# A change to a kernel

A Trainium2 kernel in Tile for eight cores. Each change is traced through the code before it is run; then its result is given, and at the end why.

## The inputs

From the reference program:

~~~python
D_MODEL = 1024
BATCH = 1
SEQ = 2048
DEPTH = 1
N_BRANCH = 4
BRANCH_W = D_MODEL // 2
DN_HEADS = 4
DN_DK = BRANCH_W // DN_HEADS
DN_DV = BRANCH_W // DN_HEADS
DN_CHUNK = 64
CONV_W = 4
GM_GROUPS = 4
GM_CH = BRANCH_W // GM_GROUPS
GM_CHUNK = 128
SW_HEADS = 8
SW_KV_HEADS = 2
SW_HD = BRANCH_W // SW_HEADS
SW_WINDOW = 128
SW_BLOCK = 128
MEM_LEN = 256
XM_HEADS = 4
XM_HD = BRANCH_W // XM_HEADS
EPS = 1e-6
NEG_INF = -1e30
IN_SPLITS = [
    3 * BRANCH_W,
    BRANCH_W,
    DN_HEADS,
    DN_HEADS,
    2 * BRANCH_W,
    BRANCH_W,
    SW_HEADS * SW_HD,
    SW_KV_HEADS * SW_HD,
    SW_KV_HEADS * SW_HD,
    BRANCH_W,
    XM_HEADS * XM_HD,
    BRANCH_W,
    N_BRANCH * D_MODEL,
]
D_IN = sum(IN_SPLITS)
kernel_name = "hybrid_parallel_gated_deltanet_gmlp_swa_memory"
_drawn_inputs = setup_float32
def setup_float32(seed: int = 0) -> dict:
    key = jax.random.key(0)
    ks = jax.random.split(key, 20)
    f32 = jnp.float32
    nrm = lambda k, shape, scale: jax.random.normal(k, shape, f32) * scale
    dt = jnp.exp(jax.random.uniform(ks[8], (DEPTH, DN_HEADS), f32,
                                    math.log(1e-3), math.log(1e-1)))
    return {
        "x": nrm(ks[0], (BATCH, SEQ, D_MODEL), 1.0),
        "mem": nrm(ks[1], (BATCH, MEM_LEN, D_MODEL), 1.0),
        "norm_pre": 1.0 + nrm(ks[2], (DEPTH, D_MODEL), 0.1),
        "norm_post": 1.0 + nrm(ks[3], (DEPTH, D_MODEL), 0.1),
        "norm_mem": 1.0 + nrm(ks[4], (DEPTH, D_MODEL), 0.1),
        "w_in": nrm(ks[5], (DEPTH, D_MODEL, D_IN), D_MODEL ** -0.5),
        "conv_w": nrm(ks[6], (DEPTH, CONV_W, 3 * BRANCH_W), CONV_W ** -0.5),
        "a_log": jnp.log(jax.random.uniform(ks[7], (DEPTH, DN_HEADS), f32, 1.0, 16.0)),
        "dt_bias": dt + jnp.log(-jnp.expm1(-dt)),
        "dn_norm": 1.0 + nrm(ks[9], (DEPTH, DN_DV), 0.1),
        "gm_norm": 1.0 + nrm(ks[10], (DEPTH, BRANCH_W), 0.1),
        "spatial_w": nrm(ks[11], (DEPTH, GM_GROUPS, GM_CHUNK, GM_CHUNK), GM_CHUNK ** -0.5),
        "spatial_b": 1.0 + nrm(ks[12], (DEPTH, GM_GROUPS, GM_CHUNK), 0.1),
        "sinks": nrm(ks[13], (DEPTH, SW_HEADS), 1.0),
        "w_mem_kv": nrm(ks[14], (DEPTH, D_MODEL, 2 * BRANCH_W), D_MODEL ** -0.5),
        "w_up": nrm(ks[15], (DEPTH, N_BRANCH, BRANCH_W, D_MODEL), BRANCH_W ** -0.5),
        "w_out": nrm(ks[16], (DEPTH, D_MODEL, D_MODEL), D_MODEL ** -0.5),
    }
def setup_float32(seed=0):
    import zlib
    import numpy as np
    out = dict(_drawn_inputs(seed))
    spreads = {}
    factors = {'norm_mem': 6.586, 'sinks': 64.0, 'dn_norm': 3.648, 'gm_norm': 8.0, 'spatial_b': 6.146}
    for name, (base, spread) in spreads.items():
        noise = np.random.default_rng([zlib.crc32(name.encode()), seed]).standard_normal(out[name].shape)
        drawn = base * np.exp(spread * noise) if base else spread * noise
        out[name] = __import__('jax').numpy.asarray(drawn.astype(out[name].dtype))
    for name, factor in factors.items():
        out[name] = (out[name] * factor).astype(out[name].dtype)
    return out
def setup_inputs():
    return {k: jnp.asarray(v).astype(jnp.bfloat16) for k, v in setup_float32(0).items()}
~~~

## The kernel

This version passes the check below. Parts that the changes do not touch are left out, as marked.

~~~python
from contextlib import ExitStack
import ml_dtypes
import numpy as np
import concourse.bass as bass
from concourse import mybir
from concourse.kernels.custom_comms.operand import get_peer_info
from concourse.libnrt import PhysicalAddress, logical_to_physical_core_id
F32 = mybir.dt.float32
BF = mybir.dt.bfloat16
U8 = mybir.dt.uint8
ALU = mybir.AluOpType
ACT = mybir.ActivationFunctionType
AX = mybir.AxisListType
EPS = 1e-6
NEG = -1e30
RG = [list(range(8))]
G0 = 5896
def input_shard_spec():
    eight = ("core_a", "core_b", "hbm")
    return {"w_mem_kv": (None, None, "hbm"), "mem": (None, ("core_a", "core_b"), None), "x": (None, eight, None)}
def _constants():
    p = np.arange(128)
# ... lines 23 to 29 left out
    first = np.concatenate([np.full((128, 128), NEG), cur], axis=1)
# ... lines 31 to 44 left out
def kernel(tc, ins, outs):
    nc = tc.nc
    out = outs[0]
    V, S, G, T, SY = nc.vector, nc.scalar, nc.gpsimd, nc.tensor, nc.sync
# ... lines 49 to 56 left out
    PS = bass.MemoryType.PSUM
    es = ExitStack()
    with es:
        es.enter_context(tc.manual_schedule())
        cst = es.enter_context(tc.tile_pool(name="cst", bufs=1))
        wp = es.enter_context(tc.tile_pool(name="wp", bufs=6))
        act = es.enter_context(tc.tile_pool(name="act", bufs=1))
        tmp = es.enter_context(tc.tile_pool(name="tmp", bufs=2))
        pp = es.enter_context(tc.tile_pool(name="pp", bufs=1, space=PS))
        def mmb(name, shape=(128, 512), dt=F32):
            return pp.tile(list(shape), dt, name=name, tag="mm", bufs=3)
        def dnb(name, shape=(128, 512), dt=F32):
            return pp.tile(list(shape), dt, name=name, tag="dn", bufs=3)
        def axb(name, shape=(128, 512), dt=F32):
            return pp.tile(list(shape), dt, name=name, tag="ax", bufs=2)
        def t2k(name, shape, dt=BF):
            return tmp.tile(list(shape), dt, name=name, tag="t2k", bufs=5)
        hal = cst.tile([128, 9, 24], BF, name="hal")
        G.memset(hal[:, 0, :], 0.0)
        att = es.enter_context(tc.tile_pool(name="att", bufs=1))
        kvh = att.tile([128, 9, 256], BF, name="kvh", tag="kvh")
# ... lines 78 to 80 left out
        warm = cst.tile([128, 512], BF, name="warm")
        V.memset(warm[:], 0.0)
        S.preload_act_table_set("natural_log_exp_and_others")
        cb = cst.tile([128, 640], BF, name="cb")
        rows = cst.tile([73, 128], BF, name="rows")
        gpr = cst.tile([8, 128], BF, name="gpr")
        S.dma_start(out=cb[:, 0:128], in_=cb_d[:, 0:128])
        dtb = cst.tile([128, 4], BF, name="dtb")
        alog = cst.tile([128, 4], BF, name="alog")
        S.dma_start(out=gpr[:], in_=ins["norm_pre"][0].rearrange("(k p) -> k p", p=128))
        ident, upper, decay = cb[:, 0:128], cb[:, 128:256], cb[:, 256:384]
        ers = ExitStack()
        early = ers.enter_context(tc.tile_pool(name="early", bufs=1))
        xt = early.tile([128, 2, 1024], BF, name="xt")
        def load(w, c0, n=512):
            for hf in range(2):
                SY.dma_start(out=w[:, hf * 4:hf * 4 + 4, :], in_=w_in[:, hf * 4:hf * 4 + 4, c0:c0 + n])
        def slab(c0, n=512):
            w = wp.tile([128, 8, n], BF, name="wslab", tag="w")
            load(w, c0, n)
            return w
        for t in range(2):
            SY.dma_start(out=xt[:, t, :], in_=x[t * 128:t * 128 + 128, :])
        wgu = wp.tile([128, 8, 520], BF, name="wslab", tag="w")
        for c0, c1 in ((0, 264), (264, 520)):
            SY.dma_start(out=wgu[:, :, c0:c1], in_=w_in[:, :, 2048 + c0:2048 + c1])
        SY.dma_start(out=dtb[:], in_=ins["dt_bias"][0:1, :].to_broadcast([128, 4]))
        SY.dma_start(out=alog[:], in_=ins["a_log"][0:1, :].to_broadcast([128, 4]))
        SY.dma_start(out=cb[:, 128:256], in_=cb_d[:, 128:256])
        wgv = slab(2568)
        SY.dma_start(out=rows[0:48, :], in_=ins["conv_w"][0].rearrange("j (t p) -> (j t) p", p=128))
        SY.dma_start(out=rows[56:64, :], in_=ins["norm_mem"][0].rearrange("(k p) -> k p", p=128))
        SY.dma_start(out=rows[65:73, :], in_=ins["norm_post"][0].rearrange("(k p) -> k p", p=128))
        SY.dma_start(out=rows[64:65, :], in_=ins["dn_norm"][0:1, :])
        SY.dma_start(out=rows[48:56, :], in_=ins["norm_pre"][0].rearrange("(k p) -> k p", p=128))
        wkv = slab(4104, 256)
        pidg = G.partition_id()
        onesb = cst.tile([128, 128], BF, name="onesb")
        G.memset(onesb[:], 1.0)
        one1 = cst.tile([128, 1], BF, name="one1")
        G.memset(one1[:], 1.0)
        kz = att.tile([128, 2, 2, 384], BF, name="kz")
# ... lines 123 to 126 left out
        def flush(everything=False):
            work = late[:] + pend[:]
            late.clear()
            pend.clear()
            for f in work:
                f()
            if everything and (late or pend):
                flush(True)
        cnt = {'b': 0, 's': 0, 'r': 0}
        def bulk():
            cnt['b'] += 1
            flush()
            return next(fill, None) is not None
        def step():
            cnt['s'] += 1 if second or third else 0
            for g in (second, third):
                if g and next(g[0], None) is None:
                    g.clear()
        def run(chain, pace=(1,)):
            for r, n in enumerate(chain):
                step()
                for _ in range(pace[r % len(pace)] if n is None else n):
                    bulk()
        wps = dnb("wps")
        for _ in range(8):
            T.matmul(wps[:], lhsT=warm[:, 0:128], rhs=warm[:], start=True, stop=True)
        ss = act.tile([128, 2, 2], F32, name="ss")
        rr = act.tile([128, 2], F32, name="rr")
        dg = act.tile([128, 128], BF, name="dg")
        hT = act.tile([128, 8, 260], BF, name="hT")
        pv = cst.tile([128, 73], F32, name="pv")
        convf = pv[:, 0:48].rearrange("p (j t) -> p j t", j=4)
        gpf = cst.tile([128, 8], F32, name="gpf")
        gmf, dnn = pv[:, 56:64], pv[:, 64:65]
        def xsum(t):
            junk = t2k("junk", (128, 1024))
            S.activation(out=junk[:, 0:512], in_=xt[:, t, 0:512], func=ACT.Square, accum_out=ss[:, t, 0:1])
            V.scalar_tensor_tensor(out=junk[:, 512:1024], in0=xt[:, t, 512:1024], scalar=1.0, in1=xt[:, t, 512:1024], op0=ALU.mult, op1=ALU.mult, accum_out=ss[:, t, 1:2])
            V.tensor_scalar(out=ss[:, t, 1:2], in0=ss[:, t, 1:2], scalar1=1.0 / 1024, scalar2=EPS, op0=ALU.mult, op1=ALU.add)
        def xrms(t):
            S.activation(out=rr[:, t:t + 1], in_=ss[:, t, 0:1], func=ACT.Ln, scale=1.0 / 1024, bias=ss[:, t, 1:2])
            S.activation(out=rr[:, t:t + 1], in_=rr[:, t:t + 1], func=ACT.Exp, scale=-0.5)
        def dummy(n):
            for _ in range(n):
                T.matmul(wps[:], lhsT=warm[:, 0:128], rhs=warm[:], start=True, stop=True)
        def xscale(t):
            if t == 0:
                V.tensor_scalar_mul(xt[:, t, :], xt[:, t, :], rr[:, t:t + 1])
            else:
                V.tensor_scalar_mul(dg[:], ident, rr[:, t:t + 1])
# ... lines 177 to 202 left out
        hs = act.tile([128, 8, 3], BF, name="hs")
        V.tensor_copy(hs[:], hT[:, :, 257:260])
        dummy(1)
        inc = hc.remote_dma_broadcast_einops(hal[:, 1:9, :], hs[:].rearrange("p k j -> p (k j)"), remote_sem=hc.sems[0], repeat="R p f -> S p R f")
        hc.wait_inc(hc.sems[0], inc, acquire=[hal[:, 1:9, :]])
        G.tensor_copy(hT[:, :, 1:4], hal[:].rearrange("p r f -> p (r f)")[:, bass.ds(pidg * 24, 24)].rearrange("p (k j) -> p k j", j=3))
        def small(name, shape=(128, 2, 4)):
            return act.tile(list(shape), F32, name=name)
# ... lines 211 to 221 left out
        S.activation(out=nea[:], in_=alog[:], func=ACT.Exp)
        V.tensor_scalar_max(beta[:], bap[:, :, 0:4], -80.0)
        S.activation(out=beta[:], in_=beta[:], func=ACT.Exp, scale=-1.0)
        V.tensor_tensor(yv[:], bap[:, :, 4:8], dtb[:].unsqueeze(1).to_broadcast([128, 2, 4]), ALU.add)
        V.scalar_tensor_tensor(out=ay[:], in0=yv[:], scalar=-1.0, in1=yv[:], op0=ALU.mult, op1=ALU.max)
        S.activation(out=ay[:], in_=ay[:], func=ACT.Exp, scale=-1.0)
        S.activation(out=ay[:], in_=ay[:], func=ACT.Ln, bias=1.0)
        V.tensor_scalar_add(beta[:], beta[:], 1.0)
        V.reciprocal(beta[:], beta[:])
        V.scalar_tensor_tensor(out=sp[:], in0=yv[:], scalar=0.0, in1=ay[:], op0=ALU.max, op1=ALU.add)
        V.scalar_tensor_tensor(out=gg[:], in0=sp[:], scalar=-1.0, in1=nea[:].unsqueeze(1).to_broadcast([128, 2, 4]), op0=ALU.mult, op1=ALU.mult)
        wk = wp.tile([128, 8, 512], BF, name="wslab", tag="w")
# ... lines 234 to 236 left out
        zs = {}
        def proj(w, i, evac, box, off=0):
            j = i % 2
            if j == 0:
                box[0] = mmb("psz", (128, 2, 256))
            ps = box[0]
            for k in range(8):
                T.matmul(ps[:, j, :], lhsT=w[:, k, off + i * 128:off + (i + 1) * 128], rhs=hT[:, k, 4:260], start=(k == 0), stop=(k == 7))
            if j == 1:
                pend.append(lambda: evac(i - 1, ps))
        def proj4(c0, evac, w=None, off=0):
            box = [None]
            if w is None:
                w = slab(c0)
            for i in range(4):
                proj(w, i, evac, box, off)
                yield 1
# ... lines 254 to 265 left out
                def evac(t=t, ps=ps):
                    S.activation(out=vn[:, t, :], in_=ps[:], func=ACT.Gelu_apprx_tanh)
                    junk = t2k("junk", (128, 512))
                    V.scalar_tensor_tensor(out=junk[:], in0=vn[:, t, :], scalar=1.0, in1=vn[:, t, :], op0=ALU.mult, op1=ALU.mult, accum_out=vs[:, t:t + 1])
# ... lines 270 to 275 left out
        vn = att.tile([128, 2, 512], BF, name="vn")
        gu = att.tile([128, 4, 256], BF, name="gu")
        vs = act.tile([128, 2], F32, name="vs")
        fill = gmuv()
        bulk()
        for _ in range(5):
# ... lines 282 to 289 left out
        dn = dns.enter_context(tc.tile_pool(name="dn", bufs=1))
        inv = ExitStack()
        dn2 = inv.enter_context(tc.tile_pool(name="dn2", bufs=1))
        gd = act.tile([128, 2, 3, 32], BF, name="gd")
# ... lines 294 to 298 left out
        sel = dn2.tile([96, 8, 128], BF, name="sel")
# ... lines 300 to 302 left out
        Tm = dn2.tile([128, 2, 4, 128], BF, name="Tm")
        TT = dn.tile([128, 2, 4, 128], BF, name="TT")
        for m in (Tm, TT):
            G.tensor_copy(m[:].rearrange("p t h c -> p (t h) c"), ident.unsqueeze(1).to_broadcast([128, 8, 128]))
        Y2 = dn2.tile([128, 2, 4, 128], BF, name="Y2")
        G.memset(Y2[:], 0.0)
        def zproj2(nm, c0):
            z = act.tile([128, 4, 256], BF, name="z" + nm)
            zs[nm] = z
            def evac(i, ps):
                th = t2k("th", (128, 2, 256))
                S.activation(out=th[:], in_=ps[:], func=ACT.Tanh, scale=0.5)
                late.append(lambda: V.scalar_tensor_tensor(out=z[:, i:i + 2, :], in0=th[:], scalar=1.0, in1=ps[:], op0=ALU.add, op1=ALU.mult))
            yield from proj4(c0, evac)
        mall = act.tile([128, 8, 256], BF, name="mall")
        qkv = dn2.tile([128, 12, 256], BF, name="qkv")
        def taps(cacc, ps, ti):
            for j in range(1, 4):
                V.scalar_tensor_tensor(out=cacc, in0=ps[:, j:j + 256], scalar=convf[:, j, ti:ti + 1], in1=cacc, op0=ALU.mult, op1=ALU.add)
        def tap0(cacc, ps, ti):
            S.activation(out=cacc, in_=ps[:, 0:256], func=ACT.Copy, scale=convf[:, 0, ti:ti + 1])
        def convmm(w, i, ps):
            for k in range(8):
                T.matmul(ps[:], lhsT=w[:, k, i * 128:(i + 1) * 128], rhs=hT[:, k, 1:260], start=(k == 0), stop=(k == 7))
# ... lines 327 to 332 left out
                def evac(ps=ps, ti=ti):
                    cacc = t2k("cacc", (128, 256), F32)
                    tap0(cacc[:], ps, ti)
                    def rest():
                        taps(cacc[:], ps, ti)
                        th = t2k("th", (128, 256))
                        S.activation(out=th[:], in_=cacc[:], func=ACT.Tanh)
                        G.tensor_mul(th[:], th[:], cacc[:])
                        G.tensor_add(qkv[:, ti, :], th[:], cacc[:])
                    pend.append(rest)
                evac()
                yield 1
        qsw = att.tile([128, 4, 256], BF, name="qsw")
        qxm = att.tile([128, 4, 256], BF, name="qxm")
        vd = att.tile([128, 3, 2, 64], BF, name="vd")
        gt = act.tile([128, 8, 4, 256], BF, name="gt")
        mT = act.tile([128, 8, 256], BF, name="mT")
        gmn = cst.tile([128, 512], BF, name="gmn")
        bsb = cst.tile([128, 4, 128], BF, name="bsb")
        wsn = cst.tile([128, 4, 128], BF, name="wsn")
        sw0 = cst.tile([128, 256], BF, name="sw0")
        sinks = cst.tile([128, 8], BF, name="sinks")
        sinkf = act.tile([128, 8], F32, name="sinkf")
        gpost = cst.tile([128, 1024], BF, name="gpost")
        def memkv():
            memT = att.tile([128, 8, 64], BF, name="memT", tag="PTm")
            dgm = att.tile([64, 64], BF, name="dgm")
# ... lines 360 to 362 left out
            wm = wp.tile([128, 8, 512], BF, name="wm", tag="w")
# ... lines 364 to 376 left out
            mkv = act.tile([128, 256], BF, name="mkv")
            S.copy(mkv[:], mps[:].rearrange("p i q -> p (i q)"))
            with tc.collective(replica_groups=RG, shared_outs=[mall[:]], sems=1) as cc:
                (recv,) = cc.sems
                inc = cc.remote_dma_broadcast_einops(mall[:], mkv[:], remote_sem=recv, repeat="R p f -> S p R f")
                cc.wait_inc(recv, inc, acquire=[mall[:]])
            yield 1
        def swkv():
# ... lines 385 to 388 left out
            kvs = act.tile([128, 256], BF, name="kvs")
            def ek():
                S.copy(kvs[:, 0:128], ps[:, 128:256])
                for kv in range(2):
                    for par in range(2):
                        S.copy(kz[par * 64:par * 64 + 64, kv, par, 128:384], ps[kv * 64:kv * 64 + 64, :])
# ... lines 395 to 400 left out
            def ev():
                S.copy(kvs[:, 128:256], ps2[:, 1, :])
                inc = hc.remote_dma_broadcast_einops(kvh[:, 1:9, :], kvs[:], remote_sem=hc.sems[1], repeat="R p f -> S p R f")
                hc.wait_inc(hc.sems[1], inc, acquire=[kvh[:, 1:9, :]])
                hcc.__exit__(None, None, None)
                prev = kvh[:].rearrange("p r f -> p (r f)")
                for kv in range(2):
                    for par in range(2):
                        G.tensor_copy(kz[par * 64:par * 64 + 64, kv, par, 0:128], prev[kv * 64:kv * 64 + 64, bass.ds(pidg * 256, 128)])
                S.copy(vd[:, 1:3], ps2[:].rearrange("p t (v c) -> p t v c", v=2))
                G.tensor_copy(vd[:, 0], prev[:, bass.ds(pidg * 256 + 128, 128)].rearrange("p (v c) -> p v c", v=2))
            pend.append(ev)
            yield 1
        def gmlp():
            for c in range(2):
                if c == 0:
                    V.tensor_scalar_mul(bsb[:], bsb[:], 0.5)
                    gub = att.tile([128, 4, 256], BF, name="gub")
# ... lines 419 to 425 left out
            wsT = att.tile([128, 4, 128], BF, name="wsT")
# ... lines 427 to 444 left out
        def gate(n):
            for hf in range(2):
                yield from proj4(G0 + n * 1024 + hf * 512, lambda i, ps: S.activation(out=gt[:, hf * 4 + i:hf * 4 + i + 2, n, :], in_=ps[:], func=ACT.Tanh, scale=0.5))
        def swa():
            V.tensor_copy(sinkf[:], sinks[:])
            rsw = act.tile([128, 2, 8], F32, name="rsw")
            oc = att.tile([128, 2, 8, 64], BF, name="oc")
            PTc = att.tile([128, 2, 2, 4, 2, 128], BF, name="PTc", tag="PTc")
            for t in range(2):
                msk = sw0[:] if t == 0 else cb[:, 384:640]
                for i2 in range(2):
                    lg = att.tile([128, 4, 256], F32, name="lg", tag="lg")
                    mx = tmp.tile([128, 4], F32, name="mx")
                    sm_ = tmp.tile([128, 4], F32, name="sm_")
                    es_ = tmp.tile([128, 4], F32, name="es_")
# ... lines 460 to 472 left out
                    Pm = att.tile([128, 4, 256], BF, name="Pm", tag="Pm", bufs=2)
# ... lines 474 to 501 left out
        def xm():
            mv = att.tile([128, 2, 512], BF, name="mv", tag="kvh")
# ... lines 504 to 514 left out
            PTm = att.tile([128, 2, 4, 256], BF, name="PTm", tag="PTm")
            xsc = 128.0 ** -0.5
            for t in range(2):
                Pm = att.tile([128, 4, 256], BF, name="Pmm", tag="Pm", bufs=2)
                mx = tmp.tile([128, 4], F32, name="mxm")
                sm_ = tmp.tile([128, 4], F32, name="smm")
# ... lines 521 to 555 left out
        def load_up(n):
            wu = wp.tile([128, 4, 1024], BF, name="wup", tag="w")
            SY.dma_start(out=wu[:], in_=ins["w_up"][0, n].rearrange("(c p) d -> p c d", p=128))
            wup[n] = wu
        yb = {1: "b", 2: "c", 3: "m", 0: "a"}
        def up(n, t=None, pool=False, bank=mmb):
            if n not in wup:
                load_up(n)
# ... lines 564 to 592 left out
        def both(a, b, na=1, nb=1):
            live = True
            while live:
                live = False
                for g, m in ((a, na), (b, nb)):
                    for _ in range(m):
                        v = next(g, None)
                        if v is not None:
                            live = True
                            yield v
        def seq(*gs):
            for g in gs:
                yield from g
        def take(g, n):
            for _ in range(n):
                yield next(g)
# ... lines 609 to 654 left out
        def attn():
            sw = swa()
            def rest():
                while "b" not in done:
                    yield 1
                yield from gmlp()
                yield from xm()
            yield from both(sw, rest())
        fill = bulk_stream()
        kacc = dn.tile([128, 4, 256], F32, name="kacc", tag="kacc")
        kth = att.tile([128, 4, 256], BF, name="kth", tag="Pm", bufs=2)
        blk = cst.tile([128, 2, 7, 64], U8, name="blk")
        memt = att.tile([64, 1024], BF, name="memt", tag="PTc")
        ms2 = act.tile([64, 1], F32, name="ms2")
# ... lines 669 to 673 left out
        R = dn2.tile([96, 128], BF, name="R")
# ... lines 675 to 697 left out
        qs = act.tile([128, 4, 256], BF, name="qs")
        aT = act.tile([128, 2, 4, 128], BF, name="aT")
        uw = act.tile([128, 2, 4, 256], BF, name="uw")
        Qt = act.tile([128, 2, 4, 128], BF, name="Qt")
        A0, A0T, A1T, B0 = (act.tile([128, 4, 128], BF, name=n) for n in ("A0", "A0T", "A1T", "B0"))
        xch = act.tile([128, 2, 4, 128], BF, name="xch")
        lk, ff, rk, irk, eg = small("lk"), small("ff"), small("rk"), small("irk"), small("eg")
        bc, nb, dl, kdl = small("bc"), small("nb"), small("dl"), small("kdl")
        def msum():
            junk = t2k("junk", (128, 1024))
            S.activation(out=junk[0:64, :], in_=memt[:], func=ACT.Square, accum_out=ms2[:])
        exs, exc, xs = ExitStack(), ExitStack(), {}
        def chain():
# ... lines 711 to 725 left out
            EB = dn.tile([128, 2, 4, 128], BF, name="EB")
            DD = dn2.tile([128, 2, 4, 128], BF, name="DD")
# ... lines 728 to 746 left out
            DI = dn.tile([128, 2, 4, 128], F32, name="DI", tag="kacc")
# ... lines 748 to 753 left out
            Nn = dn2.tile([128, 2, 4, 128], BF, name="Nn")
# ... lines 755 to 762 left out
            kd = dn.tile([128, 2, 4, 128], BF, name="kd")
            vk = dn.tile([128, 2, 4, 2, 128], BF, name="vk")
            def side():
                bcst = lambda a, t: a[:, t, :].unsqueeze(2).to_broadcast([128, 4, 128])
                for t in range(2):
                    kt = axb("kt", (128, 4, 128), BF)
                    for h in range(4):
                        T.transpose(kt[:, h, :], qkv[:, 4 + h, t * 128:(t + 1) * 128], ident)
# ... lines 771 to 775 left out
                for t in range(2):
                    kt = axb("vt", (128, 4, 128), BF)
                    for h in range(4):
                        T.transpose(kt[:, h, :], qkv[:, 8 + h, t * 128:(t + 1) * 128], ident)
# ... lines 780 to 783 left out
                for t in range(2):
                    ts_ = slice(t * 128, (t + 1) * 128)
                    kq = axb("kq", (128, 4, 128))
                    for h in range(4):
                        T.matmul(kq[:, h, :], lhsT=qkv[:, 4 + h, ts_], rhs=qkv[:, h, ts_], start=True, stop=True)
                    V.tensor_mul(aT[:, t], kq[:], DD[:, t])
                    yield 1
                S.activation(out=qs[:], in_=qkv[:, 0:4, :], func=ACT.Square, scale=0.128)
                G.tensor_mul(EB[:].rearrange("p t h c -> p h t c"), EB[:].rearrange("p t h c -> p h t c"), qkv[:, 0:4, :].rearrange("p h (t c) -> p h t c", t=2))
                yield 1
            sd = side()
            def half(ap, b, which):
                return ap.rearrange("p h (n two b) -> p h n two b", two=2, b=b)[:, :, :, which, :]
            def predicate(dst, src, b, lv, which):
                m = blk[:, which, lv, :].rearrange("p (n b) -> p n b", b=b)
                V.copy_predicated(half(dst, b, which), m.unsqueeze(1).to_broadcast([128, 4, 64 // b, b]), src)
            for lv in range(7):
                b = 1 << lv
                for t in range(2):
                    Yp = dnb("Yp", (128, 4, 64))
                    for h in range(4):
                        T.matmul(Yp[:, h, :], lhsT=Nn[:, t, h, :], rhs=half(Tm[:, t], b, 0)[:, h], start=True, stop=True)
                    Yh = Yp[:].rearrange("p h (n b) -> p h n b", b=b)
                    if lv == 0:
                        predicate(Tm[:, t], Yh, b, lv, 0)
                        predicate(TT[:, t], half(Nn[:, t], b, 1), b, lv, 1)
                    else:
                        S.copy(half(Y2[:, t], b, 0), Yh)
                    if t == 1:
                        next(sd, None)
                    yield None
                if lv == 0:
                    continue
                for t in range(2):
                    Y = Y2[:, t]
                    Z = dnb("Z", (128, 2, 4, 64))
# ... lines 820 to 826 left out
                    yield None
            while next(sd, None) is not None:
                yield None
            inv.close()
            ex = exs.enter_context(tc.tile_pool(name="ex", bufs=1))
            xs["x"] = ex.tile([128, 512 + 8 * 1024], BF, name="xall")
            G.memset(xs["x"][:, 0:512], 0.0)
            xs["cc"] = exc.enter_context(tc.collective(replica_groups=RG, shared_outs=[xs["x"][:, 512:]], sems=1))
            for t in range(2):
                for hp in range(2):
                    up_ = dnb("up_", (128, 2, 256))
                    for j in range(2):
                        h = hp * 2 + j
                        T.matmul(up_[:, j, :], lhsT=TT[:, t, h, :], rhs=vk[:, t, h].rearrange("p a c -> p (a c)"), start=True, stop=True)
                    for j in range(2):
                        S.activation(out=uw[:, t, hp * 2 + j, :], in_=up_[:, j, :], func=ACT.Copy, scale=bc[:, t, hp * 2 + j:hp * 2 + j + 1])
                yield None
            for hp in range(2):
                m0 = dnb("m0", (128, 2, 256))
                for j in range(2):
                    h = hp * 2 + j
                    T.matmul(m0[:, j, :], lhsT=kd[:, 0, h, :], rhs=uw[:, 0, h, :], start=True, stop=True)
                S.copy(B0[:, hp * 2:hp * 2 + 2, :], m0[:, :, 0:128])
                V.tensor_sub(A0[:, hp * 2:hp * 2 + 2, :], DI[:, 0, hp * 2:hp * 2 + 2, :], m0[:, :, 128:256])
            m1 = dnb("m1", (128, 4, 128))
            for h in range(4):
                T.matmul(m1[:, h, :], lhsT=uw[:, 1, h, 128:256], rhs=kd[:, 1, h, :], start=True, stop=True)
            V.tensor_sub(A1T[:], DI[:, 1], m1[:])
            yield 2
            ap_ = dnb("ap_", (128, 4, 128))
            for h in range(4):
                T.matmul(ap_[:, h, :], lhsT=A0[:, h, :], rhs=A1T[:, h, :], start=True, stop=True)
            S.copy(xch[:, 0], ap_[:])
            bp_ = dnb("bp_", (128, 4, 128))
            for h in range(4):
                T.matmul(bp_[:, h, :], lhsT=A1T[:, h, :], rhs=B0[:, h, :], start=True, stop=False)
                T.matmul(bp_[:, h, :], lhsT=kd[:, 1, h, :], rhs=uw[:, 1, h, 0:128], start=False, stop=True)
            S.copy(xch[:, 1], bp_[:])
            for t in range(2):
                aw = dnb("aw", (128, 4, 128))
                for h in range(4):
                    T.matmul(aw[:, h, :], lhsT=uw[:, t, h, 128:256], rhs=aT[:, t, h, :], start=True, stop=True)
                V.tensor_sub(Qt[:, t], EB[:, t], aw[:])
            m1 = dnb("m1", (128, 4, 128))
            for h in range(4):
                T.matmul(m1[:, h, :], lhsT=uw[:, 0, h, 128:256], rhs=kd[:, 0, h, :], start=True, stop=True)
# ... lines 873 to 879 left out
        xall = xs["x"]
        cc = xs["cc"]
        inc = cc.remote_dma_broadcast_einops(xall[:, 512:].rearrange("p (r f) -> p r f", r=8), xch[:].rearrange("p a h c -> p (a h c)"), remote_sem=cc.sems[0], repeat="R p f -> S p R f")
        cc.wait_inc(cc.sems[0], inc, acquire=[xall[:, 512:]])
        exc.close()
        for _ in range(8):
            step()
            bulk()
        Sin = act.tile([128, 2, 512], BF, name="Sin")
        def scan():
            state = lambda j: xall[:, j * 1024:j * 1024 + 512]
            for j in range(1, 7):
                ps = dnb("scn")
                A = xall[:, j * 1024 + 512:j * 1024 + 1024]
                for h in range(4):
# ... lines 895 to 898 left out
            yield None
            ps = dnb("scn1")
            for h in range(4):
                T.matmul(ps[:, h * 128:(h + 1) * 128], lhsT=A0T[:, h, :], rhs=Sin[:, 0, h * 128:(h + 1) * 128], start=True, stop=True)
# ... lines 903 to 911 left out
        load_up(0)
        wo = []
        for hf in range(2):
            wo_ = wp.tile([128, 4, 1024], BF, name="wo", tag="w")
            SY.dma_start(out=wo_[:], in_=ins["w_out"][0].rearrange("(k p) d -> p k d", p=128)[:, hf * 4:hf * 4 + 4, :])
            wo.append(wo_)
        xr = act.tile([128, 1024], BF, name="xr")
        SY.dma_start(out=xr[:], in_=x[0:128, :])
        xr2 = act.tile([128, 2, 512], BF, name="xr2")
        SY.dma_start(out=xr2[:], in_=x[128:256, :].rearrange("(q k) (h c) -> (k h) q c", q=2, h=2))
        S.preload_act_table_set("natural_log_exp_and_others")
        pos = []
        o2s, dgr = [], {}
        r8 = act.tile([128, 2, 4], F32, name="r8")
        def za_(t):
            return zs["a"][:, :, t * 128:(t + 1) * 128]
        def dn_norm(t):
            st = (dnb if t else axb)("st", (128, 4))
            for h in range(4):
                for i, m in enumerate((o2s[t][:, h], qs[:, h, t * 128:(t + 1) * 128])):
                    T.matmul(st[:, h:h + 1], lhsT=m, rhs=one1[:], start=(i == 0), stop=(i == 1))
            r = r8[:, t]
            S.activation(out=r, in_=st[:], func=ACT.Ln, scale=1.0 / 128, bias=EPS + 128 * EPS * EPS)
            S.activation(out=r, in_=r, func=ACT.Exp, scale=-0.5)
            d = t2k("dgr", (128, 4, 128))
            dgr[t] = d
            for h in range(2):
                S.activation(out=d[:, h], in_=ident, func=ACT.Copy, scale=r[:, h:h + 1])
            G.tensor_tensor(d[:, 2:4], ident.unsqueeze(1).to_broadcast([128, 2, 128]), r[:, 2:4].unsqueeze(2).to_broadcast([128, 2, 128]), ALU.mult)
        def dn_scale(t):
            pm = (dnb if t else axb)("pm", (128, 4, 128))
            T.matmul(pm[:].rearrange("p a c -> p (a c)"), lhsT=onesb[:], rhs=dgr[t][:].rearrange("p a c -> p (a c)"), start=True, stop=True)
            V.tensor_mul(za_(t), za_(t), pm[:])
        def dn_out():
            flush()
            for t in range(2):
                ps = dnb("po", (128, 4, 128))
                pos.append(ps)
                for h in range(4):
                    T.matmul(ps[:, h, :], lhsT=uw[:, t, h, 0:128], rhs=aT[:, t, h, :], start=True, stop=False)
                    T.matmul(ps[:, h, :], lhsT=Sin[:, t, h * 128:(h + 1) * 128], rhs=Qt[:, t, h, :], start=False, stop=True)
            for t in range(2):
                o2 = t2k("o2", (128, 4, 128))
                S.activation(out=o2[:], in_=pos[t][:], func=ACT.Square)
                o2s.append(o2)
                V.scalar_tensor_tensor(out=za_(t), in0=pos[t][:], scalar=dnn, in1=za_(t), op0=ALU.mult, op1=ALU.mult)
# ... lines 958 to 967 left out
        flush(True)
        fin = es.enter_context(tc.tile_pool(name="fin", bufs=1))
        every = fin.tile([128, 8, 1024], BF, name="every")
        every2 = fin.tile([128, 2, 8, 512], BF, name="every2")
        res = act.tile([128, 1024], BF, name="res")
        res2 = act.tile([128, 2, 512], BF, name="res2")
        ov = out[0].rearrange("(r t p) d -> t p r d", t=2, p=128)
        ov2 = out[0].rearrange("(r q k) (h c) -> q (k h) r c", q=4, k=64, h=2)
        groups = ((1, 2), (4, 5), (3, 6), (7,))
        cc = es.enter_context(tc.collective(replica_groups=RG, shared_outs=[every[:], every2[:]], sems=12))
        gpT = pv[:, 65:73].rearrange("p (h j) -> p j h", h=2)
        def out_mm():
            po = [axb("pof") for _ in range(2)]
            fs = act.tile([128, 2], F32, name="fs", bufs=2)
            junk = t2k("junk", (128, 1024))
            for kh in range(2):
                for hf in range(2):
                    for k in range(kh * 4, kh * 4 + 4):
                        T.matmul(po[hf][:], lhsT=mT[:, k, 0:128], rhs=wo[k // 4][:, k % 4, hf * 512:(hf + 1) * 512], start=(k == 0), stop=(k == 7))
                    if kh == 1:
                        S.activation(out=junk[:, hf * 512:hf * 512 + 512], in_=po[hf][:], func=ACT.Square, accum_out=fs[:, hf:hf + 1])
                        if hf == 0:
                            S.activation(out=fs[:, 0:1], in_=fs[:, 0:1], func=ACT.Copy, scale=0.25 / 1024, bias=EPS)
            return po, fs
        def out_norm(po, fs):
            S.activation(out=fs[:, 1:2], in_=fs[:, 1:2], func=ACT.Ln, scale=0.25 / 1024, bias=fs[:, 0:1])
            S.activation(out=fs[:, 1:2], in_=fs[:, 1:2], func=ACT.Exp, scale=-0.5, bias=float(np.log(0.5)))
            ro = t2k("ro", (128, 1024))
            a, b = slice(0, 512), slice(512, 1024)
            S.activation(out=ro[:, a], in_=po[0][:], func=ACT.Copy, scale=fs[:, 1:2])
            V.scalar_tensor_tensor(out=ro[:, b], in0=po[1][:], scalar=fs[:, 1:2], in1=gpost[:, b], op0=ALU.mult, op1=ALU.mult)
            V.tensor_mul(ro[:, a], ro[:, a], gpost[:, a])
            V.tensor_add(res[:], ro[:], xr[:])
        def out_piece(q):
            bank = mmb if q else dnb
            sq = t2k("sq", (128, 4, 2, 64, 2))
            oT = t2k("oT", (128, 4, 64, 2))
            fs = act.tile([128, 1], F32, name="fs2", bufs=2)
            for j in range(4):
                if j != 1:
                    ps = bank("poT", (128, 1 if j else 2, 2, 64))
                for h in range(2):
                    d0 = (h * 4 + j) * 128
                    for k in range(8):
                        T.matmul(ps[:, j if j < 2 else 0, h, :], lhsT=wo[k // 4][:, k % 4, d0:d0 + 128], rhs=mT[:, k, 128 + q * 64:192 + q * 64], start=(k == 0), stop=(k == 7))
                if j:
                    js = slice(0 if j == 1 else j, j + 1)
                    n = js.stop - js.start
                    for i in range(n):
                        S.activation(out=sq[:, js.start + i], in_=ps[:, i].unsqueeze(3).to_broadcast([128, 2, 64, 2]), func=ACT.Square)
                    V.tensor_tensor(oT[:, js].rearrange("p j k h -> p j h k"), ps[:], gpT[:, js].unsqueeze(3).to_broadcast([128, n, 2, 64]), ALU.mult)
                yield 1
            ssp = axb("ssp", (128, 1))
            for j in range(4):
                for h in range(2):
                    T.matmul(ssp[:], lhsT=sq[:, j, h].rearrange("p k r -> p (k r)"), rhs=one1[:], start=(j + h == 0), stop=(j == 3 and h == 1))
            tr = axb("tr", (128, 4, 128), BF)
            for j in range(4):
                T.transpose(tr[:, j, :], oT[:, j].rearrange("p k h -> p (k h)"), ident)
            S.activation(out=fs[:], in_=ssp[:], func=ACT.Ln, scale=0.25 / 1024, bias=EPS)
            S.activation(out=fs[:], in_=fs[:], func=ACT.Exp, scale=-0.5, bias=float(np.log(0.5)))
            V.scalar_tensor_tensor(out=res2[:, q, :], in0=tr[:].rearrange("p j c -> p (j c)"), scalar=fs[:], in1=xr2[:, q, :], op0=ALU.mult, op1=ALU.add)
            yield 1
        def deliver(n):
            def store(a, b, st, mine=False):
                sl = slice(a, b, st)
                if n == 0:
                    SY.dma_start(out=ov[0][:, sl, :], in_=res[:].unsqueeze(1) if mine else every[:, sl, :])
                else:
                    src = res2[:, n - 1, :].unsqueeze(1) if mine else every2[:, n - 1, sl, :]
                    SY.dma_start(out=ov2[n + 1][:, sl, :], in_=src)
            for arm in tc.SwitchCoreId([mybir.EngineType.Pool, mybir.EngineType.SP]):
                rank, node = arm.logical % 8, arm.pa.node_id
                first = arm.logical - rank
                root = PhysicalAddress.from_phys(logical_to_physical_core_id(first, node), node_id=node)
                slot = lambda r: every[:, r, :] if n == 0 else every2[:, n - 1, r, :]
                if rank:
                    to = get_peer_info(arm.pa, root)
                    cc.remote_dma(slot(rank), res[:] if n == 0 else res2[:, n - 1, :], remote_sem=cc.sems[n * 4 + [rank in g for g in groups].index(True)], pid=to.peer_pid, routing_id=to.peer_routing_id, dma_engine_mask=to.peer_dma_mask)
                else:
                    if n == 0:
                        cc.wait_entry_barrier(synchronizes=[every[:], every2[:]])
                    store(0, 1, 1, True)
                    for i, g in enumerate(groups):
                        total = 0
                        for r in g:
                            peer = PhysicalAddress.from_phys(logical_to_physical_core_id(first + r, node), node_id=node)
                            total += bin(get_peer_info(peer, arm.pa).peer_dma_mask).count("1")
                        cc.wait_inc(cc.sems[n * 4 + i], total, acquire=[slot(r) for r in g])
                        store(g[0], g[-1] + 1, g[-1] - g[0] if len(g) > 1 else 1)
        fill = seq(up(0, 0), *(up(n, ("p", q), n == 2, mmb if (q * 3 + i) % 2 else dnb) for q in range(2) for i, n in enumerate((2, 3, 0))))
        bulk()
        dn_norm(1)
# ... lines 1061 to 1067 left out
        bulk()
        deliver(0)
        while bulk():
            pass
        flush(True)
        first = out_piece(0)
        second_ = out_piece(1)
        for _ in range(4):
            next(first)
        next(second_)
        next(first)
        next(second_)
        deliver(1)
        for _ in range(3):
            next(second_)
        deliver(2)
~~~

## The check

Each version is built for the chip and then run in the instruction-level simulator with its race detector on. The run must end, and the outputs must be finite and agree with the reference within bounds. A version can fail by a data race, a semaphore race, a deadlock, NaN or inf, wrong values, a read of memory that it has not written, or a refusal by the build. The simulator fills memory that was never written with NaN and refuses most reads of bytes that still belong to an earlier tile. Tile gives a tile its slot at its first write; tiles of one tag take their slots in the order in which the code first writes them, while other ready work may be reordered; a deadlock over slots is found when the kernel is built.

## Change 1, to the kernel above

~~~diff
--- before.py
+++ after.py
@@ -917,6 +917,7 @@
             wo.append(wo_)
         xr = act.tile([128, 1024], BF, name="xr")
         SY.dma_start(out=xr[:], in_=x[0:128, :])
+        PIECE = ((0, 64, 0, slice(0, 128)), (64, 32, 1, slice(0, 64)), (96, 32, 1, slice(64, 128)))
         xr2 = act.tile([128, 2, 512], BF, name="xr2")
         SY.dma_start(out=xr2[:], in_=x[128:256, :].rearrange("(q k) (h c) -> (k h) q c", q=2, h=2))
         S.preload_act_table_set("natural_log_exp_and_others")
@@ -972,9 +973,10 @@
         res = act.tile([128, 1024], BF, name="res")
         res2 = act.tile([128, 2, 512], BF, name="res2")
         ov = out[0].rearrange("(r t p) d -> t p r d", t=2, p=128)
-        ov2 = out[0].rearrange("(r q k) (h c) -> q (k h) r c", q=4, k=64, h=2)
+        tv = out[0].rearrange("(r k) (h c) -> r k h c", r=8, h=2)
+        ov2 = [tv[:, 128 + o:128 + o + n].rearrange("r k h c -> (k h) r c") for o, n, _, _ in PIECE]
         groups = ((1, 2), (4, 5), (3, 6), (7,))
-        cc = es.enter_context(tc.collective(replica_groups=RG, shared_outs=[every[:], every2[:]], sems=12))
+        cc = es.enter_context(tc.collective(replica_groups=RG, shared_outs=[every[:], every2[:]], sems=16))
         gpT = pv[:, 65:73].rearrange("p (h j) -> p j h", h=2)
         def out_mm():
             po = [axb("pof") for _ in range(2)]
@@ -999,51 +1001,53 @@
             V.tensor_mul(ro[:, a], ro[:, a], gpost[:, a])
             V.tensor_add(res[:], ro[:], xr[:])
         def out_piece(q):
-            bank = mmb if q else dnb
-            sq = t2k("sq", (128, 4, 2, 64, 2))
-            oT = t2k("oT", (128, 4, 64, 2))
-            fs = act.tile([128, 1], F32, name="fs2", bufs=2)
+            off, n_, sl_, pt = PIECE[q]
+            bank = mmb if q == 1 else dnb
+            sq = t2k("sq", (128, 4, 2, n_, 2))
+            oT = t2k("oT", (128, 4, n_, 2))
+            fs = act.tile([128, 1], F32, name="fs2", bufs=2)[0:2 * n_]
             for j in range(4):
                 if j != 1:
-                    ps = bank("poT", (128, 1 if j else 2, 2, 64))
+                    ps = bank("poT", (128, 1 if j else 2, 2, n_))
                 for h in range(2):
                     d0 = (h * 4 + j) * 128
                     for k in range(8):
-                        T.matmul(ps[:, j if j < 2 else 0, h, :], lhsT=wo[k // 4][:, k % 4, d0:d0 + 128], rhs=mT[:, k, 128 + q * 64:192 + q * 64], start=(k == 0), stop=(k == 7))
+                        T.matmul(ps[:, j if j < 2 else 0, h, :], lhsT=wo[k // 4][:, k % 4, d0:d0 + 128], rhs=mT[:, k, 128 + off:128 + off + n_], start=(k == 0), stop=(k == 7))
                 if j:
                     js = slice(0 if j == 1 else j, j + 1)
                     n = js.stop - js.start
                     for i in range(n):
-                        S.activation(out=sq[:, js.start + i], in_=ps[:, i].unsqueeze(3).to_broadcast([128, 2, 64, 2]), func=ACT.Square)
-                    V.tensor_tensor(oT[:, js].rearrange("p j k h -> p j h k"), ps[:], gpT[:, js].unsqueeze(3).to_broadcast([128, n, 2, 64]), ALU.mult)
-                yield 1
-            ssp = axb("ssp", (128, 1))
+                        S.activation(out=sq[:, js.start + i], in_=ps[:, i].unsqueeze(3).to_broadcast([128, 2, n_, 2]), func=ACT.Square)
+                    V.tensor_tensor(oT[:, js].rearrange("p j k h -> p j h k"), ps[:], gpT[:, js].unsqueeze(3).to_broadcast([128, n, 2, n_]), ALU.mult)
+                yield 1
+            ssp = axb("ssp", (2 * n_, 1))
             for j in range(4):
                 for h in range(2):
                     T.matmul(ssp[:], lhsT=sq[:, j, h].rearrange("p k r -> p (k r)"), rhs=one1[:], start=(j + h == 0), stop=(j == 3 and h == 1))
-            tr = axb("tr", (128, 4, 128), BF)
+            tr = axb("tr", (2 * n_, 4, 128), BF)
             for j in range(4):
                 T.transpose(tr[:, j, :], oT[:, j].rearrange("p k h -> p (k h)"), ident)
-            S.activation(out=fs[:], in_=ssp[:], func=ACT.Ln, scale=0.25 / 1024, bias=EPS)
-            S.activation(out=fs[:], in_=fs[:], func=ACT.Exp, scale=-0.5, bias=float(np.log(0.5)))
-            V.scalar_tensor_tensor(out=res2[:, q, :], in0=tr[:].rearrange("p j c -> p (j c)"), scalar=fs[:], in1=xr2[:, q, :], op0=ALU.mult, op1=ALU.add)
+            S.activation(out=fs, in_=ssp[:], func=ACT.Ln, scale=0.25 / 1024, bias=EPS)
+            S.activation(out=fs, in_=fs, func=ACT.Exp, scale=-0.5, bias=float(np.log(0.5)))
+            V.scalar_tensor_tensor(out=res2[pt, sl_, :], in0=tr[:].rearrange("p j c -> p (j c)"), scalar=fs, in1=xr2[pt, sl_, :], op0=ALU.mult, op1=ALU.add)
             yield 1
         def deliver(n):
+            _, _, sl_, pt = PIECE[n - 1]
             def store(a, b, st, mine=False):
                 sl = slice(a, b, st)
                 if n == 0:
                     SY.dma_start(out=ov[0][:, sl, :], in_=res[:].unsqueeze(1) if mine else every[:, sl, :])
                 else:
-                    src = res2[:, n - 1, :].unsqueeze(1) if mine else every2[:, n - 1, sl, :]
-                    SY.dma_start(out=ov2[n + 1][:, sl, :], in_=src)
+                    src = res2[pt, sl_, :].unsqueeze(1) if mine else every2[pt, sl_, sl, :]
+                    SY.dma_start(out=ov2[n - 1][:, sl, :], in_=src)
             for arm in tc.SwitchCoreId([mybir.EngineType.Pool, mybir.EngineType.SP]):
                 rank, node = arm.logical % 8, arm.pa.node_id
                 first = arm.logical - rank
                 root = PhysicalAddress.from_phys(logical_to_physical_core_id(first, node), node_id=node)
-                slot = lambda r: every[:, r, :] if n == 0 else every2[:, n - 1, r, :]
+                slot = lambda r: every[:, r, :] if n == 0 else every2[pt, sl_, r, :]
                 if rank:
                     to = get_peer_info(arm.pa, root)
-                    cc.remote_dma(slot(rank), res[:] if n == 0 else res2[:, n - 1, :], remote_sem=cc.sems[n * 4 + [rank in g for g in groups].index(True)], pid=to.peer_pid, routing_id=to.peer_routing_id, dma_engine_mask=to.peer_dma_mask)
+                    cc.remote_dma(slot(rank), res[:] if n == 0 else res2[pt, sl_, :], remote_sem=cc.sems[n * 4 + [rank in g for g in groups].index(True)], pid=to.peer_pid, routing_id=to.peer_routing_id, dma_engine_mask=to.peer_dma_mask)
                 else:
                     if n == 0:
                         cc.wait_entry_barrier(synchronizes=[every[:], every2[:]])
@@ -1070,14 +1074,18 @@
         while bulk():
             pass
         flush(True)
-        first = out_piece(0)
-        second_ = out_piece(1)
-        for _ in range(4):
-            next(first)
-        next(second_)
-        next(first)
-        next(second_)
+        p0, p1, p2 = (out_piece(q) for q in range(3))
+        def go(p, n):
+            for _ in range(n):
+                next(p)
+        go(p0, 4)
+        go(p1, 1)
+        go(p0, 1)
+        go(p1, 1)
         deliver(1)
-        for _ in range(3):
-            next(second_)
+        go(p1, 2)
+        go(p2, 2)
+        go(p1, 1)
         deliver(2)
+        go(p2, 3)
+        deliver(3)
~~~

### Trace

1. The diff, in order.
 - `PIECE` is new: (0, 64, 0, 0:128), (64, 32, 1, 0:64), (96, 32, 1, 64:128).
 - `tv` and the list `ov2` replace the four-way output view. `sems` goes from 12 to 16.
 - `out_piece` takes its row offset, row count, `res2`/`xr2` slot and partition range from `PIECE`. `fs` is sliced to `[0:2 * n_]`; `ssp` and `tr` get `2 * n_` partitions.
 - `deliver` slices `res2` and `every2` by `pt, sl_`, and indexes `ov2[n - 1]`.
 - The tail drives three generators and adds `deliver(3)`.

2. Do the output rows still tile the tensor? `tv` has r=8, so k runs over 256 rows per rank. Piece 0 covers rows 128 to 191, piece 1 192 to 223, piece 2 224 to 255; `ov[0]` still covers 0 to 127. In `(k h) r c` the k step is 1024 elements and the h step 512, so k and h merge into one step. Views have 128, 64 and 64 partitions, equal to the lengths of `pt`. Every row is written once.

3. Does `xr2` hold the right residual at `xr2[pt, sl_, :]`? The load puts row 128 + q*64 + k, half h, at partition 2k+h, slot q. Piece 1 has k = 0 to 31 of q=1, hence partitions 0 to 63. Piece 2 has k = 32 to 63, hence partitions 64 to 127. The residual sits at the addresses that the code names.

4. Generator counts. `out_piece` yields four times in the j loop and once at the end, so five. `p0` gets 4+1; `p1` gets 1+1+2+1; `p2` gets 2+3. Each `deliver(n)` comes after the last step of piece n-1, so its `res2` part has been traced before the send. No `StopIteration` is raised.

5. Semaphores. The index is n*4 + i: n=0 uses 0 to 3, n=3 uses 12 to 15, and `sems=16` supplies them all. Each sender to a group and the wait for that group use the same n and i, and no index serves two pieces. `deliver(0)` evaluates `PIECE[-1]`, which is legal and unused on its n == 0 branches. The wait total is still the popcount of the peer masks.

6. Slots. Does a third piece exhaust a tag? Tag `t2k` has 5 buffers and three pieces write six tiles. `p0` has finished reading its `sq` and `oT` through the `ssp` matmuls and transposes before `p2` first writes in the traced order, so its slots can be released. The third `fs2` reuses the slot of `p0`, whose last reader is `p0`'s final Vector instruction. `ax` has two buffers, taken as `ssp`, `tr` piece by piece. `p2` draws `poT` from `dn`, which `p0` no longer holds. No waiting cycle appears.

7. PSUM. `poT` for j=0 and 1 is (128, 2, 2, 32) fp32, 512 bytes per partition, in one bank. Each accumulation group finishes before the next `start=True`, so clearing the written-bits loses no open sum. `T.matmul(ssp[:], lhsT=sq[:, j, h]...)` for a small piece has 64 stationary columns and 64 output partitions. `T.transpose(tr[:, j, :], ...)` takes [128, 64] to [64, 128] in BF, 1 KiB per partition. All of these start at partition 0, which fits the operands.

8. Remote writes: `every2[pt, sl_, r, :]` for pieces 1 and 2 share slot 1 but use partitions 0 to 63 and 64 to 127. They share no bytes; each store follows the wait on its own semaphores. The sources `res2[0:64, 1]` and `res2[64:128, 1]` are disjoint as well, so piece 2 does not overwrite bytes that the send of piece 1 may still be reading.

9. The final Vector instruction by piece: `V.scalar_tensor_tensor(out=res2[pt, sl_, :], in0=tr[:]..., scalar=fs, in1=xr2[pt, sl_, :], ...)`.
 - Piece 0: `tr`, `fs`, `xr2` and `res2` all start at partition 0, 128 long.
 - Piece 1: all start at partition 0, 64 long.
 - Piece 2: `tr` is in PSUM from partition 0; `fs` is in SBUF from partition 0 (`[0:2 * n_]` is `[0:64]`); `xr2[64:128, 1, :]` is in SBUF from partition 64; the output starts at 64.
 
 Is an output shifted against its input the trouble? The printed `S.copy(kz[par * 64:par * 64 + 64, kv, par, 128:384], ps[kv * 64:kv * 64 + 64, :])` shifts by 64 in two of its four trips, so a move between starts 0 and 64 from one input is accepted.

10. Are the two SBUF inputs of piece 2 legal together? One is the pointer scalar `fs` at start 0, quadrant 0; the other is `xr2` at start 64, quadrant 2. The Trainium skill (VectorE: DVE Perf Modes) says that the back end compares the start partitions of the SBUF inputs of a `scalar_tensor_tensor`, its pointer scalar included, and refuses with NCC_IBIR297 when they differ. The exception it names is a pointer scalar in PSUM; `fs` comes from `act`, an SBUF pool. The tensor `in0` lies in PSUM and so does not enter the comparison, but 0 against 64 remains. No line moves `fs` to partition 64, and none moves `xr2`'s second half down. The instruction is emitted on every schedule, by the last `next` on `p2`.

11. Would it otherwise hang? The hang clause counts two SBUF tensor inputs, and here there is only one, so that clause does not apply. The values would also be right: lane i of `fs` and `tr` is row 96 + i//2, matching `xr2[64 + i]`. The fault is therefore the operand rule alone.

12. Weighing. Rows, generator counts, semaphores, slots and remote bytes all close. What remains is the piece-2 `scalar_tensor_tensor`, whose SBUF scalar and SBUF tensor start at partitions 0 and 64. It would be met at build time, before any run, and depends on no schedule. The forecast is a refusal by the build; the remaining doubt is whether this build applies that back-end comparison.

Verdict before the run: the build refuses it (chance of passing: 24 in 100).

### Result

The version passed the check.

## Why change 1 passed

A near version was refused by the build:

~~~text
ValueError: Not enough space for pool "ex" with 17 kb per partition, max_allocated=0 in MemoryType.SB. There was 16.53125 kb per partition left
Pool allocated at kernel.py:927
~~~

From that version to this one (the hunks that bear on the fault; 3 others are left out):

~~~diff
--- before.py
+++ after.py
@@ -918,8 +918,7 @@
         xr = act.tile([128, 1024], BF, name="xr")
         SY.dma_start(out=xr[:], in_=x[0:128, :])
-        PIECE = ((0, 64), (64, 32), (96, 32))
-        xr2 = act.tile([128, 3, 512], BF, name="xr2")
-        for q, (o, n) in enumerate(PIECE):
-            SY.dma_start(out=xr2[0:2 * n, q, :], in_=x[128 + o:128 + o + n, :].rearrange("k (h c) -> (k h) c", h=2))
+        PIECE = ((0, 64, 0, slice(0, 128)), (64, 32, 1, slice(0, 64)), (96, 32, 1, slice(64, 128)))
+        xr2 = act.tile([128, 2, 512], BF, name="xr2")
+        SY.dma_start(out=xr2[:], in_=x[128:256, :].rearrange("(q k) (h c) -> (k h) q c", q=2, h=2))
         S.preload_act_table_set("natural_log_exp_and_others")
         pos = []
@@ -971,10 +970,10 @@
         fin = es.enter_context(tc.tile_pool(name="fin", bufs=1))
         every = fin.tile([128, 8, 1024], BF, name="every")
-        every2 = fin.tile([128, 3, 8, 512], BF, name="every2")
+        every2 = fin.tile([128, 2, 8, 512], BF, name="every2")
         res = act.tile([128, 1024], BF, name="res")
-        res2 = act.tile([128, 3, 512], BF, name="res2")
+        res2 = act.tile([128, 2, 512], BF, name="res2")
         ov = out[0].rearrange("(r t p) d -> t p r d", t=2, p=128)
         tv = out[0].rearrange("(r k) (h c) -> r k h c", r=8, h=2)
-        ov2 = [tv[:, 128 + o:128 + o + n].rearrange("r k h c -> (k h) r c") for o, n in PIECE]
+        ov2 = [tv[:, 128 + o:128 + o + n].rearrange("r k h c -> (k h) r c") for o, n, _, _ in PIECE]
         groups = ((1, 2), (4, 5), (3, 6), (7,))
         cc = es.enter_context(tc.collective(replica_groups=RG, shared_outs=[every[:], every2[:]], sems=16))
@@ -1031,7 +1030,8 @@
             S.activation(out=fs, in_=ssp[:], func=ACT.Ln, scale=0.25 / 1024, bias=EPS)
             S.activation(out=fs, in_=fs, func=ACT.Exp, scale=-0.5, bias=float(np.log(0.5)))
-            V.scalar_tensor_tensor(out=res2[0:2 * n_, q, :], in0=tr[:].rearrange("p j c -> p (j c)"), scalar=fs, in1=xr2[0:2 * n_, q, :], op0=ALU.mult, op1=ALU.add)
+            V.scalar_tensor_tensor(out=res2[pt, sl_, :], in0=tr[:].rearrange("p j c -> p (j c)"), scalar=fs, in1=xr2[pt, sl_, :], op0=ALU.mult, op1=ALU.add)
             yield 1
         def deliver(n):
+            _, _, sl_, pt = PIECE[n - 1]
             def store(a, b, st, mine=False):
                 sl = slice(a, b, st)
~~~

The version holds because the third output piece is packed into buffers that do not grow. `xr2` and `res2` stay `[128, 2, 512]`: piece 1 uses slot 1, partitions 0 to 63, and piece 2 uses slot 1, `slice(64, 128)`. The load, the sends, the stores and the final add address those same halves, and the two halves share no bytes.

The near version gave each piece its own slot. Each extra slot costs 512 × 2 = 1,024 bytes per partition, so `xr2` and `res2` together add 2 KiB to pool `act`, which is still open when `ex` is opened. `ex` holds `512 + 8 * 1024` BF elements, 17,408 bytes, or 17 KiB. The message reports 16.53125 KiB left, 480 bytes short. Without the extra 2 KiB, 18.53125 KiB would remain, if nothing else differs at that point. `every2` also shrinks, by 8 KiB, but it is in `fin`, opened later; whether the larger `fin` would have fitted is not run.

Deciding rule, from the message: a pool must fit in the space the earlier pools leave.

The packing makes `scalar_tensor_tensor` read `fs` at partition 0 and `xr2` at 64. The pass shows that this check accepts that; the Trainium skill says the compiler back end refuses it. The two disagree, and the chip is not run.

The trace in hindsight. Step 10 went wrong, and steps 11 and 12 rested on it. Step 10 set the scalar `fs` against `xr2` and assumed that the check applies the NCC_IBIR297 comparison, which the skill page gives to the compiler back end. Step 11 was right that the hang clause does not apply and that the values agree, but its last sentence, "The fault is therefore the operand rule alone", names a fault that this check does not report. Step 12 made the refusal its forecast and kept that assumption only as a remaining doubt. The operands were read correctly: partitions 0 and 64, both in SBUF, `in0` in PSUM. The check described is a build plus a simulator, and nothing printed says that it includes that back-end refusal.

No step visited SBUF space, the thing that actually separated this version from its neighbour. `act.tile([128, 2, 512], BF, name="xr2")` and the matching `res2` and `every2` lines are unchanged by the change, so the space for `ex` was settled by reading the unchanged shapes. Steps 3 and 8 did close the packing itself: the residual sits at the addresses read, and the shared slot has disjoint partition ranges. The counts in steps 4, 5 and 7 recount correctly.

To carry over. When an output is cut into more pieces, check whether they reuse partitions of existing slots or add slots to a pool that is open while a later large pool must fit. Keep a refusal that a skill page assigns to the compiler back end separate from what the stated check is known to enforce.
